# A change to a kernel

A Trainium2 kernel in raw Bass. Each change is traced through the code before it is run; then its result is given, and at the end why.

## The inputs

From the reference program:

~~~python
D_MODEL = 1024
BATCH = 1
SEQ = 512
DEPTH = 2
HEAD_DIM = 64
N_HEADS_A = D_MODEL // HEAD_DIM
WIDTH_A = N_HEADS_A * HEAD_DIM
N_Q_HEADS_B = D_MODEL // HEAD_DIM
N_KV_HEADS_B = 4
GROUP_B = N_Q_HEADS_B // N_KV_HEADS_B
WIDTH_B = N_Q_HEADS_B * HEAD_DIM
KV_WIDTH_B = N_KV_HEADS_B * HEAD_DIM
WINDOW = 128
Q_BLOCK = 128
ROT_DIM = HEAD_DIM // 4
ROPE_THETA = 500000.0
EPS = 1e-6
N_A_LAYERS = DEPTH // 2
N_B_LAYERS = DEPTH - N_A_LAYERS
DEPTH_2 = 1
D_MIX = D_MODEL
HG_HEADS = 4
HG_DK = 128
HG_DV = 128
HG_WIDTH = HG_HEADS * HG_DV
HG_CHUNK = 64
SA_HEADS = 4
SA_HEAD_DIM = 64
SA_WIDTH = SA_HEADS * SA_HEAD_DIM
IDX_HEADS = 8
IDX_DIM = 32
IDX_TOPK_MAX = 256
IDX_TOPK_DIV = 4
CV_WIDTH = D_MIX - HG_WIDTH - SA_WIDTH
CV_WIDTH_FILTER = 31
D_FF = 4 * D_MODEL
N_MOD = 6
NEG_BIG = -1e30
TINY = 1e-30
D_IN = sum(IN_SIZES)
_drawn_inputs = setup_inputs
def setup_inputs(seed=0):
    out = dict(first_inputs(seed))
    for name, value in second_inputs(seed + 1).items():
        if name != "x":
            out[name + "_2"] = value
    return out
def setup_inputs(seed=0):
    import zlib
    import numpy as np
    out = dict(_drawn_inputs(seed))
    spreads = {}
    factors = {'norm_a_g': 7.429,
     'b_forget': 4.405,
     'qnorm_a_g': 8.0,
     'knorm_a_g': 8.0,
     'kv_norm_g': 8.0,
     'knorm_b_g': 8.0,
     'norm_b_g': 8.0,
     'qnorm_b_g': 8.0,
     'sinks': 64.0,
     'norm_mix_w_2': 31.368,
     'hg_onorm_w_2': 64.0,
     'cv_b_2': 200.0,
     'cv_ln_w_2': 200.0,
     'cv_ln_b_2': 200.0,
     'ada_b_2': 7.212,
     'norm_mlp_w_2': 8.0,
     'cv_w_2': 12.502,
     'mlp_w1_2': 7.846,
     'mlp_w2_2': 7.245}
    for name, (base, spread) in spreads.items():
        noise = np.random.default_rng([zlib.crc32(name.encode()), seed]).standard_normal(out[name].shape)
        drawn = base * np.exp(spread * noise) if base else spread * noise
        out[name] = __import__('jax').numpy.asarray(drawn.astype(out[name].dtype))
    for name, factor in factors.items():
        out[name] = (out[name] * factor).astype(out[name].dtype)
    return out
~~~

## The kernel

This version passes the check below. Parts that the changes do not touch are left out, as marked.

~~~python
import math
import numpy as np
import concourse.bass as bass
from concourse import mybir
from contextlib import ExitStack
D = 1024
SEQ = 512
P = 128
KT = D // P
NQ = SEQ // P
DH = 64
WIDTH_A = 1024
EPS = 1e-6
SLOTS = 4
AHEAD = 3
# ... lines 16 to 20 left out
VEC = {}
# ... lines 22 to 25 left out
N_VEC = _at
# ... lines 27 to 37 left out
class Unit:
    def __init__(self, base, j=0, i=0, per=0):
        self.n = i * per + (base + j)
        self.slot = (base + j) % SLOTS
        self.of_slot = i * (per // SLOTS) + (base + j) // SLOTS
        self.of_pair = i * (per // 2) + (base + j) // 2
        self.bank = (base + j) % 2
        self.of_bank = i * (per // 2) + (base + j) // 2
def wait(eng, sem, value):
    if not isinstance(value, int) or value > 0:
        eng.wait_ge(sem, value)
# ... lines 49 to 67 left out
        self.eng, self.sem, self.base, self.here, self.i, self.per = eng, sem, 0, 0, 0, 0
# ... lines 69 to 73 left out
def repeated(eng, turns, body, link=None, first=0):
    start = link.here if link else 0
    body(first)
    if turns - first > 1:
        if link:
            per = link.here - start
            link.base += link.here - per
            link.here = 0
            link.per = per
            link.base -= per * first
            with eng.Fori(first + 1, turns) as i:
                link.i = i
                body(i)
                assert link.here == per or per == 0, (link.here, per)
            link.base += per * (turns - 1) + per
            link.here = 0
            link.i = link.per = 0
        else:
            with eng.Fori(first + 1, turns) as i:
                body(i)
def build(nc, a, out):
# ... lines 95 to 97 left out
    with ctx:
        def sb(name, shape, dt=f32):
            return ctx.enter_context(nc.sbuf_tensor(name, shape, dt))
        sems = {}
        def sem(name):
            counter, base = AFTER.get(name, (name, 0))
            if counter not in sems:
                sems[counter] = ctx.enter_context(nc.semaphore(counter))
            return sems[counter]
        def since(name):
            return AFTER.get(name, (name, 0))[1]
        def mark(name, count):
            return sem(name), count + since(name)
# ... lines 111 to 113 left out
        w32 = sb("w32", [P, 2, KT, P])
        wH, wL = sb("wH", [P, SLOTS, KT, P], f32r), sb("wL", [P, SLOTS, KT, P], f32r)
        adaw = sb("adaw", [P, 2, KT, P])
# ... lines 117 to 119 left out
        causal = band[:, 1, :]
        ones = sb("ones", [P, P])
# ... lines 122 to 128 stand in the diff
        sinkb = sb("sinkb", [P, 16])
        cs = sb("cs", [P, 2, SEQ])
# ... lines 131 to 140 left out
        qraw, kraw, vraw = sb("qraw", [P, SEQ]), sb("kraw", [P, SEQ]), sb("vraw", [P, SEQ])
# ... lines 142 to 151 left out
        vb = sb("vb", [P, 4, NQ, DH])
        kg, vg = kn, vp[:, :, 0:DH]
        c_dram = nc.dram_tensor("c_dram", [16, SEQ], f32).ap()
# ... lines 155 to 168 stand in the diff
        svp = vb[:, :, :, :].rearrange("p a b c -> p (a b c)").rearrange("p (q d) -> p q d", q=NQ)
        ca, cb, cth2 = [rms[:, 1, :], rinv[:, 1, :]], tmp, sq
# ... lines 171 to 187 left out
        S = [ctx.enter_context(nc.psum_tensor(f"S{n}", [P, SEQ], f32)) for n in range(2)]
        T = [ctx.enter_context(nc.psum_tensor(f"T{n}", [P, SEQ], f32)) for n in range(2)]
        O = ctx.enter_context(nc.psum_tensor("O", [P, SEQ], f32))
        N = ctx.enter_context(nc.psum_tensor("N", [P, SEQ], f32))
        w_here = [sem(f"w_here{n}") for n in range(2)]
        w_hi, w_lo, gemm_done = sem("w_hi"), sem("w_lo"), sem("gemm_done")
        UA, UOA, UKV, UB, UOB, UI, UH, UOM, UM = 1, 33, 41, 45, 61, 69, 82, 98, 106
        NU = UM + 4 * 16
        def cols(w, c):
            return w[0, :, bass.ds(c, P)].rearrange("(k p) n -> p k n", p=P)
        block = ctx.enter_context(nc.Block())
        A_AT = [0, P, 3 * P, 6 * P]
# ... lines 200 to 203 left out
        def _(sp):
            sp.dma_start(xin, a["x"][0].rearrange("(q p) d -> p q d", p=P)).then_inc(sem("x_here"), 16)
            for name, rows in VEC_ROWS:
                t = a[name]
                flat = t.rearrange("(r p) -> r p", p=P) if len(t.shape) == 1 else t.rearrange("a (r p) -> (a r) p", p=P)
                sp.dma_start(vecs[VEC[name]:VEC[name] + rows, :], flat).then_inc(sem("vec_here"), 16)
            for n, name in enumerate(["qnorm_a_g", "knorm_a_g", "qnorm_b_g", "knorm_b_g"]):
                t = a[name]
                col = t.rearrange("(p o) -> p o", o=1) if len(t.shape) == 1 else t.rearrange("o p -> p o")
                for half in range(2):
                    sp.dma_start(gains[half * DH:(half + 1) * DH, n:n + 1], col).then_inc(sem("vec_here"), 16)
            sp.dma_start(bfg[:, :], a["b_forget"].rearrange("o p -> p o")).then_inc(sem("vec_here"), 16)
            sp.dma_start(taps[:, :], a["cv_w_2"].rearrange("o t (c p) -> (o t c) p", p=P)).then_inc(sem("vec_here"), 16)
            sp.dma_start(sinkb[:, :], a["sinks"][0:1, :].partition_broadcast(P)).then_inc(sem("vec_here"), 16)
            sp.dma_start(posi[:, :], a["positions"].rearrange("(a s) -> a s", a=1).partition_broadcast(P)
                         ).then_inc(sem("pos_here"), 16)
# ... lines 220 to 244 stand in the diff
            def group_b(g):
# ... lines 246 to 259 stand in the diff
            def head(t):
                for j, c in enumerate((1, 0, 2, 3)):
                    load_unit(Unit(UH, j, t, 4), cols(wi, t * P + 512 * c))
            for t in range(4):
                head(t)
            for n in range(8):
                load_unit(Unit(UOM, n), cols(a["w_out_2"], n * P))
# ... lines 267 to 273 left out
            sp.wait_ge(sem("o_stored"), 16 * NQ)
        @block.gpsimd
        def _(pool):
            g = nc.gpsimd
            link = Link(pool, sem("pool_link"))
            g.memset(ones[:, :], 1.0).then_inc(sem("const"), 1)
# ... lines 280 to 300 left out
            def split_lo(u):
                pool.wait_ge(w_hi, u.n + 1)
                wait(pool, gemm_done, u.n - (SLOTS - 1))
                g.tensor_tensor(wL[:, u.slot], w32[:, u.slot % 2], wH[:, u.slot].bitcast(f32),
                                ALU.subtract).then_inc(w_lo, 1)
            def split_next(u):
                if u.n + AHEAD < NU:
                    split_lo(Unit(u.n + AHEAD))
# ... lines 309 to 340 stand in the diff
            link(g.iota(jj, pattern=[[0, P]], base=0, channel_multiplier=1),
# ... lines 342 to 371 left out
            def differences(t, steps):
                for step in steps:
# ... lines 374 to 380 left out
                    wait(pool, sem("h_x"), (t * 9 + (step - 1 if step > 1 else 0)) + since("h_x"))
                    if step == 1:
                        pool.wait_ge(sem("h_diff"), t * 9 + 1 + since("h_diff"))
                        whole = lambda x: x.rearrange("p (c k) -> p c k", c=4)
                        g.tensor_tensor(whole(dd[:, 1, :]), whole(gf)[:, :, P - 1:P].broadcast_to((P, 4, P)), whole(gf),
                                        ALU.subtract).then_inc(sem("h_diff"), 1)
# ... lines 387 to 394 left out
                    else:
                        g.tensor_tensor(d[:, :, 1, :], c[:, :, 1, :], mid, ALU.subtract).then_inc(sem("h_diff"), 1)
# ... lines 397 to 416 left out
        mm = nc.tensor.matmul
        v, s = nc.vector, nc.scalar
        def rsqrt_scalar(link, which, scale, taken, done):
            link(s.activation(rinv[:, which, :], N[:, :], ACT.Ln, bias=epsc[:, 0:1], scale=scale))
            s.activation(rms[:, which, :], N[:, :], ACT.Identity, bias=epsc[:, 0:1], scale=scale).then_inc(taken, 1)
# ... lines 422 to 431 left out
        def square(act, key, k, x_ready, before=0):
# ... lines 433 to 494 left out
        FIRST, SECOND = range(KT // 2), range(KT // 2, KT)
# ... lines 496 to 517 left out
        def take_logits(dve, ph, t, h, bias, blocks=range(NQ)):
            for q in blocks:
                w = (q + 1) * P
                dve.wait_ge(sem(f"{ph}_scores"), t * 8 + (4 * h + q + 1) + since(f"{ph}_scores"))
                if q == 0:
                    wait(dve, sem(f"{ph}_exps"), t * 8 + 4 * h + since(f"{ph}_exps"))
                v.memset(stat[:, h, 0, q:q + 1], 0.0)
                v.tensor_tensor_reduce(out=logits[:, A_AT[q]:A_AT[q] + w], in0=S[q % 2][:, 0:w], in1=bias(h, q),
                                       scale=-1.0, scalar=HUGE, op0=ALU.add, op1=ALU.min,
                                       accum_out=stat[:, h, 1, q:q + 1]).then_inc(sem(f"{ph}_logits"), 1)
# ... lines 528 to 535 left out
        def normalise(dve, link, ph, t, h):
            for q in range(NQ):
                w = (q + 1) * P
                dve.wait_ge(sem(f"{ph}_exps"), t * 8 + (4 * h + q + 1) + since(f"{ph}_exps"))
                link(v.reciprocal(stat[:, h, 3, q:q + 1], stat[:, h, 2, q:q + 1]))
                v.tensor_scalar(probs[:, A_AT[q]:A_AT[q] + w], probs[:, A_AT[q]:A_AT[q] + w],
                                stat[:, h, 3, q:q + 1], None, ALU.mult).then_inc(sem(f"{ph}_probs"), 1)
# ... lines 543 to 552 left out
        def take_turned(dve, ph, t, h):
            for kt in range(NQ):
                dve.wait_ge(sem(f"{ph}_pT"), t * 8 + (4 * h + kt + 1) + since(f"{ph}_pT"))
                if kt == 0:
                    wait(dve, sem(f"{ph}_o"), t * 2 + h + since(f"{ph}_o"))
                v.tensor_copy(probsT[:, AT_AT[kt]:AT_AT[kt] + SEQ - kt * P], T[kt % 2][:, 0:SEQ - kt * P]
                              ).then_inc(sem(f"{ph}_pT_out"), 1)
# ... lines 560 to 567 left out
        def raw_scalar(act, ph, n, which, u, dst, used):
            act.wait_ge(gemm_done, u.n + 1)
            if used is not None:
                wait(act, *used)
            s.activation(sq[:, which, :], G[u.bank][:, :], ACT.Square).then_inc(sem(f"{ph}_sq{which}"), 1)
            s.activation(dst[:, :], G[u.bank][:, :], ACT.Copy).then_inc(sem(f"{ph}_raw{which}"), 1)
        def sum_tensor(pe, ph, n, which, n_free):
# ... lines 575 to 577 left out
            mm(N[:, :], pair1[:, :], sq[:, which, :], start=True, stop=True).then_inc(sem(f"{ph}_sum{which}"), 1)
# ... lines 579 to 581 left out
        def normed_vector(dve, link, ph, n, which, src, dst, gain, used, done):
# ... lines 583 to 586 left out
            v.scalar_tensor_tensor(out=dst, in0=src[:, :], scalar=gains[:, gain:gain + 1], in1=rinv[:, which, :],
                                   op0=ALU.mult, op1=ALU.mult).then_inc(done, 1)
        def gate_vector(dve, ph, t, z, th, o_ready):
# ... lines 590 to 592 left out
            v.tensor_tensor(og[:, :], O[:, :], sg[:, :], ALU.mult).then_inc(sem(f"{ph}_gated"), 1)
# ... lines 594 to 597 left out
        def gated_high(act, ph, t, H):
            act.wait_ge(sem(f"{ph}_gated"), t + 1 + since(f"{ph}_gated"))
            s.activation(H[:, bass.ds(t, 1), :], og[:, :].unsqueeze(1), ACT.Copy).then_inc(sem(f"{ph}_gated_hi"), 1)
        def gated_low(dve, ph, t, H, L):
            dve.wait_ge(sem(f"{ph}_gated_hi"), t + 1 + since(f"{ph}_gated_hi"))
            v.tensor_tensor(L[:, bass.ds(t, 1), :], og[:, :].unsqueeze(1), H[:, bass.ds(t, 1), :].bitcast(f32),
                            ALU.subtract).then_inc(sem(f"{ph}_gated_lo"), 1)
        def add_output(dve, ph, unit, gate=None, key=None):
            for n in range(KT):
                u = unit(n)
                dve.wait_ge(gemm_done, u.n + 1)
                if gate is None:
                    v.tensor_tensor(xT[:, n, :], G[u.bank][:, :], xT[:, n, :], ALU.add).then_inc(sem(f"x_{ph}"), 1)
                else:
                    v.scalar_tensor_tensor(out=xT[:, n, :], in0=G[u.bank][:, :], scalar=modT[:, gate + n:gate + n + 1],
                                           in1=xT[:, n, :], op0=ALU.mult, op1=ALU.add).then_inc(sem(f"x_{ph}"), 1)
                if key and n:
# ... lines 615 to 627 stand in the diff
                pe.wait_ge(sem("b_q"), t + 1)
            wait(pe, sem("b_exps"), t * 8 + 4 * h)
            for q in range(NQ):
                at = [0, P, 0, 2 * P][q]
                w, k0 = B_W[q], max(q - 1, 0) * P
                mm(S[q // 2][:, at:at + w], qn[lo:hi, q * P:(q + 1) * P], kg[lo:hi, k0:k0 + w], start=True, stop=False)
# ... lines 634 to 644 left out
        def exps_b(act, t, h, head):
            act.wait_ge(sem("b_negmax"), t * 2 + (h + 1))
            wait(act, sem("b_pT"), t * 4 + 2 * h)
            for q in range(NQ):
                at = [0, P, 0, 2 * P][q]
# ... lines 650 to 670 left out
        def take_turned_b(dve, t, h):
            for n, w in ((0, 4), (1, 3)):
# ... lines 673 to 675 left out
                v.tensor_copy(probsT[:, n * 512:n * 512 + w * P], T[n][:, 0:w * P]).then_inc(sem("b_pT_out"), 1)
        def mix_b(pe, t, h):
            if h == 0:
                wait(pe, sem("b_gated"), t)
# ... lines 680 to 686 left out
        def _(pe):
# ... lines 688 to 697 left out
            nc.tensor.transpose(O[:, 192:254], taps[:, :], ident[0:62, 0:62]).then_inc(sem("vec_turned"), 1)
# ... lines 699 to 708 left out
            def pair_a(t, attend=True):
                def half(j, part, free):
                    gemm(pe, Unit(UA, j, t, 4), hi1, lo1, free, part=part)
                def attention(step, *args, **blocks):
                    if attend:
                        step(pe, "a", t - 1, *args, **blocks)
# ... lines 715 to 727 stand in the diff
                half(2, SECOND, None)
                if attend:
                    mix_values(pe, "a", t - 1, 0, v_a, mark("a_gated", t - 1))
                sum_tensor(pe, "a", t, 0, mark("a_sum1_taken", t))
                half(3, FIRST, mark("a_raw1", t + 1))
                attention(turn_probs, 1, blocks=(0, 1))
                sum_tensor(pe, "a", t, 1, mark("a_sum0_taken", t + 1))
                half(3, SECOND, None)
# ... lines 736 to 742 stand in the diff
            scores(pe, "a", 7, 0, True)
            scores(pe, "a", 7, 1, True)
            for h in range(2):
                turn_probs(pe, "a", 7, h)
                mix_values(pe, "a", 7, h, v_a, mark("a_gated", 7))
            for n in range(8):
# ... lines 749 to 755 stand in the diff
                     mark("lo_kv", 0) if n == 0 else None)
                if n in (1, 2):
                    sum_tensor(pe, "bk", 0, n - 1, mark("bk_sum0_taken", 1) if n == 2 else None)
                if n in (2, 3):
                    pe.wait_ge(sem("bk_normed"), n - 1)
                    pe.wait_ge(sem("bk_sum1_taken" if n == 2 else "bk_turn_taken"), 1)
                    mm(N[:, :], turnm[:, :], tmp[:, n - 2, :], start=True, stop=True).then_inc(sem("bk_turned"), 1)
# ... lines 763 to 769 left out
            def pair_b(t, attend, first):
                u0, u1, n = t["u"][0], t["u"][1], t["n"]
                free0 = mark("bv_raw", 1) if first else mark("b_raw0", n)
                free1 = mark("bv_raw", 2) if first else mark("b_zraw", n)
                gemm(pe, u0, hi2, lo2, free0, mark("lo_b", 0) if first else None, part=FIRST)
# ... lines 775 to 790 stand in the diff
                    turn_b(pe, n - 1, 1)
                    mix_b(pe, n - 1, 1)
            def group_b(g):
                static = isinstance(g, int)
                pair_b(dict(n=g * 2, u=(Unit(UB, 0, g, 4), Unit(UB, 1, g, 4)), gprev=g), not (static and g == 0), static and g == 0)
                pair_b(dict(n=g * 2 + 1, u=(Unit(UB, 2, g, 4), Unit(UB, 3, g, 4)), gprev=g + 1), True, False)
# ... lines 797 to 803 left out
            turn_b(pe, 7, 1)
            mix_b(pe, 7, 1)
# ... lines 806 to 813 stand in the diff
                     mark("lo_mix", 0) if n == 0 else None)
            gemm(pe, Unit(UI, 3), hi2, lo2, mark("i_raw", 2))
            pe.wait_ge(sem("i_raw"), 3)
            for q in range(NQ):
                last = nc.tensor.transpose(T[0][:, q * P:(q + 1) * P], vraw[:, q * P:(q + 1) * P], ident[:, :])
# ... lines 819 to 879 left out
            def sum_h(t):
# ... lines 881 to 884 left out
                mm(N[:, :], ones[:, :], sq[:, 0, :], start=True, stop=True).then_inc(sem("h_sum"), 1)
# ... lines 886 to 973 left out
        def _(act):
            link = Link(act, sem("act_link"))
            s.preload_act_table_set("natural_log_exp_and_others")
            def split_hi(u):
                act.wait_ge(w_here[u.slot % 2], u.of_pair * 16 + 16)
                wait(act, gemm_done, u.n - (SLOTS - 1))
                s.activation(wH[:, u.slot], w32[:, u.slot % 2], ACT.Copy).then_inc(w_hi, 1)
# ... lines 981 to 993 left out
            cond = vecT[:, VEC["c_2"]:VEC["c_2"] + KT]
            silu_scalar_1(act, link, "c", 0, cond, cth[:, :])
            silu_scalar_2(act, "c", 0, cth[:, :])
            act.wait_ge(gemm_done, 1)
# ... lines 998 to 1004 left out
            def load_c(t):
# ... lines 1006 to 1008 left out
                act.dma_start(cbias[:, :, :], c_dram[bass.ds(t * 2, 2), :].partition_broadcast(P)
                              ).then_inc(sem("c_here"), 16)
            def pair_a(t, attend=True):
                split_hi(Unit(UA + AHEAD, 0, t, 4))
                if attend:
# ... lines 1014 to 1019 stand in the diff
                if attend:
                    exps(act, "a", t - 1, 1)
                load_c(t)
                act.wait_ge(gemm_done, u.n + 1)
                wait(act, sem("a_vturn"), t)
                s.activation(vraw[:, :], G[u.bank][:, :], ACT.Copy).then_inc(sem("a_vraw"), 1)
# ... lines 1026 to 1029 left out
                act.wait_ge(gemm_done, u.n + 1)
                wait(act, sem("a_silu"), t)
                s.activation(zraw[:, :], G[u.bank][:, :], ACT.Copy).then_inc(sem("a_zraw"), 1)
# ... lines 1033 to 1042 left out
            repeated(act, 8, pair_a, link, first=1)
            exps(act, "a", 7, 0)
            exps(act, "a", 7, 1)
            gated_high(act, "a", 7, hi2)
# ... lines 1047 to 1052 stand in the diff
            norm_high(act, "kv")
            split_next(Unit(UKV, 0))
# ... lines 1055 to 1062 left out
            for n in range(2):
                u = Unit(UKV, 2 + n)
                act.wait_ge(gemm_done, u.n + 1)
                s.activation([vraw, zraw][n][:, :], G[u.bank][:, :], ACT.Copy).then_inc(sem("bv_raw"), 1)
# ... lines 1067 to 1076 left out
            def pair_b(n, u0, u1, ahead, attend):
                split_hi(ahead[0])
                if attend:
# ... lines 1080 to 1085 stand in the diff
                act.wait_ge(gemm_done, u1.n + 1)
                wait(act, sem("b_silu"), n)
                s.activation(zraw[:, :], G[u1.bank][:, :], ACT.Copy).then_inc(sem("b_zraw"), 1)
                act.wait_ge(sem("b_zraw"), n + 1)
                silu_scalar_1(act, link, "b", n, zraw[:, :], th[:, :])
                if attend:
                    gated_high(act, "b", n - 1, hi1)
                silu_scalar_2(act, "b", n, th[:, :])
# ... lines 1094 to 1115 left out
            def raw(n):
                u = Unit(UI, n)
                act.wait_ge(gemm_done, u.n + 1)
                if n == 3:
                    act.wait_ge(sem("lo_mix"), KT + since("lo_mix"))
                s.activation(places[n][0], G[u.bank][:, :], ACT.Copy, scale=places[n][1]).then_inc(sem("i_raw"), 1)
# ... lines 1122 to 1159 left out
            def attend_c():
                for n in range(4):
                    exps(act, "c", *divmod(n, 2))
                    terms(CONV_CUTS[n + 10], CONV_CUTS[n + 11])
                    if n >= 2:
                        act.wait_ge(sem("c_gated"), n - 1 + since("c_gated"))
                        s.activation(hi1[:, 2 + n, :], og[:, :], ACT.Copy).then_inc(sem("c_gated_hi"), 1)
# ... lines 1167 to 1208 left out
            def raw_h(t, j, dst, used):
                u = Unit(UH, j, t, 4)
                act.wait_ge(gemm_done, u.n + 1)
                wait(act, sem(used), t + since(used))
                s.activation(dst[:, :], G[u.bank][:, :], ACT.Copy).then_inc(sem(f"h_raw{j}"), 1)
            def norm_head(t):
                act.wait_ge(sem("h_o"), t + 1 + since("h_o"))
                wait(act, sem("h_normed"), t)
                s.activation(sq[:, 0, :], O[:, :], ACT.Square).then_inc(sem("h_sq"), 1)
                act.wait_ge(sem("h_sum"), t + 1 + since("h_sum"))
                rsqrt_scalar(link, 0, 1.0 / P, sem("h_meansq"), sem("h_root"))
            def gated_h(t):
                act.wait_ge(sem("h_gated"), t + 1 + since("h_gated"))
                s.activation(hi1[:, bass.ds(t, 1), :], og[:, :].unsqueeze(1), ACT.Copy).then_inc(sem("h_gated_hi"), 1)
            def conv_norm():
# ... lines 1224 to 1234 left out
                for k in range(2):
                    act.wait_ge(sem("cv_gated"), k + 1)
                    s.activation(hi1[:, 6 + k, :], cth2[:, k, :], ACT.Copy).then_inc(sem("cv_gated_hi"), 1)
# ... lines 1238 to 1253 left out
            def quarter(c, ahead=True):
                for n in range(16):
                    if n < 8:
                        u = Unit(UM, n, c, 16)
                        act.wait_ge(gemm_done, u.n + 1)
                        wait(act, sem("f_sq"), c * 8 + (n - 1))
                        s.activation(tmp[:, n % 2, :], G[u.bank][:, :], ACT.Relu).then_inc(sem("f_relu"), 1)
# ... lines 1261 to 1264 left out
                    if 1 <= n < 9:
                        wait(act, sem("f_sq"), c * 8 + n)
                        s.activation(hi1[:, n - 1, :], rms[:, (n - 1) % 2, :], ACT.Copy).then_inc(sem("f_hi"), 1)
# ... lines 1268 to 1271 left out
            for q in range(NQ):
                for half in range(2):
                    act.wait_ge(sem("y_turned"), 2 * q + half + 1)
                    s.activation(xin[:, q, half * 512:half * 512 + 512], T[half][:, :], ACT.Copy
                                 ).then_inc(sem("y_out"), 1)
                act.wait_ge(sem("y_out"), 2 * q + 2)
                act.dma_start(out[0, q * P:(q + 1) * P, :], xin[:, q, :]).then_inc(sem("o_stored"), 16)
# ... lines 1279 to 1284 stand in the diff
                v.tensor_copy(xT[:, k, :], T[k % 2][:, :]).then_inc(sem("x_copied"), 1)
                if k:
                    add_square(dve, "a", k - 1)
            add_square(dve, "a", KT - 1)
            dve.wait_ge(sem("vec_turned"), 1)
            link(v.tensor_copy(vecT[:, :], O[:, 0:N_VEC]), v.tensor_copy(invf[:, :], O[:, 128:129]),
# ... lines 1291 to 1297 left out
            if True:
# ... lines 1299 to 1301 left out
                for dst, quarter in ((sinb, 0.0), (cosb, 0.25)):
                    link(v.tensor_scalar(num.bitcast(i32), ang, 1.0 / TWO_PI, quarter, ALU.mult, ALU.add))
                    link(v.tensor_copy(t0, num.bitcast(i32)))
                    for n, part in enumerate(TURN_PARTS):
                        link(v.scalar_tensor_tensor(out=(dst[:, :]), in0=t0, scalar=-part, in1=ang if n == 0 else dst[:, :],
                                                    op0=ALU.mult, op1=ALU.add))
                    link(v.tensor_scalar(dst[:, :], dst[:, :], quarter * TWO_PI, PI_DOWN, ALU.add, ALU.min))
# ... lines 1309 to 1315 stand in the diff
            v.tensor_tensor_scan(fz[:, 3, :], fz[:, 0, :], fz[:, 2, :], 0.0, ALU.mult, ALU.add
# ... lines 1317 to 1335 stand in the diff
                dve.wait_ge(sem("a_vturn"), t + 1)
                v.tensor_copy(vp[:, :, :], T[0][:, :].rearrange("p (q d) -> p q d", q=NQ)).then_inc(sem("a_v"), 1)
                silu_vector_1(dve, "a", t, zraw[:, :], th[:, :])
# ... lines 1339 to 1347 stand in the diff
            norm_vector(dve, link, "kv")
            dve.wait_ge(sem("lo_kv"), KT + since("lo_kv"))
            norm_vector(dve, link, "b")
            dve.wait_ge(sem("sines"), 2)
            def rotate(n, which, src, dst, ph, rot_ready, done):
# ... lines 1353 to 1355 left out
                v.tensor_tensor(dst, tmp2[:, 0, :], tmp2[:, 1, :], ALU.add).then_inc(done, 1)
            for n in range(2):
                normed_vector(dve, link, "bk", 0, n, [qraw, kraw][n], tmp[:, n, :], 3, mark("lo_b", KT), sem("bk_normed"))
# ... lines 1359 to 1361 left out
            for n in range(2):
                dve.wait_ge(sem("bv_turn"), n + 1)
                v.tensor_copy(vb[:, 2 * n:2 * n + 2, :, :].rearrange("p g q d -> p q g d"),
                              T[0][:, :].rearrange("p (q g d) -> p q g d", q=NQ, g=2)).then_inc(sem("bv_out"), 1)
            def load_group(g, scores_used, o_used):
                wait(dve, sem("b_scores"), scores_used)
                if isinstance(g, int) and g == 0:
                    dve.wait_ge(sem("kd_here"), 16 * 8)
                    dve.wait_ge(sem("bv_out"), 2)
# ... lines 1371 to 1377 stand in the diff
                    maxima_b(dve, link, n - 1, 1, n * 2 - 1)
                    take_turned_b(dve, n - 1, 0)
                dve.wait_ge(sem("b_root0"), n + 1)
                rsqrt_vector(link, 0)
                v.scalar_tensor_tensor(out=qraw[:, :], in0=qraw[:, :], scalar=gains[:, 2:3], in1=rinv[:, 0, :],
                                       op0=ALU.mult, op1=ALU.mult).then_inc(sem("b_normed"), 1)
                dve.wait_ge(sem("b_normed"), n + 1)
# ... lines 1385 to 1390 stand in the diff
                    take_turned_b(dve, n - 1, 1)
                silu_vector_1(dve, "b", n, zraw[:, :], th[:, :])
                if attend:
                    gate_vector(dve, "b", n - 1, None, None, mark("b_o", 2 * n))
                    gated_low(dve, "b", n - 1, hi1, lo1)
                silu_vector_2(dve, "b", n, zraw[:, :], th[:, :], mark("b_gated", n))
                if g is not None:
# ... lines 1398 to 1405 stand in the diff
            normalise_b(dve, link, 7, 0)
# ... lines 1407 to 1413 left out
            dve.wait_ge(sem("ada_done"), 48)
# ... lines 1415 to 1434 left out
            def index_score(q, h):
                n, w = 8 * q - 8 + h, (q + 1) * P
                part = sel[:, A_AT[q]:A_AT[q] + w]
                dve.wait_ge(sem("i_relu"), n + 1)
                relu = [th, sg][n % 2][:, 0:w]
                if h == 0:
                    v.tensor_scalar(part, relu, iwp[:, q, h:h + 1], None, ALU.mult).then_inc(sem("i_acc"), 1)
                else:
                    wait(dve, sem("i_acc"), n)
                    v.scalar_tensor_tensor(out=part, in0=relu, scalar=iwp[:, q, h:h + 1], in1=part, op0=ALU.mult,
                                           op1=ALU.add).then_inc(sem("i_acc"), 1)
            for q in range(1, NQ):
                for h in range(8):
                    index_score(q, h)
                part = sel[:, A_AT[q]:A_AT[q] + (q + 1) * P]
# ... lines 1450 to 1465 left out
            for n in range(4):
# ... lines 1467 to 1472 left out
                if n % 2:
# ... lines 1474 to 1477 left out
                    v.tensor_copy(og[:, :], O[:, :]).then_inc(sem("c_gated"), 1)
                    dve.wait_ge(sem("c_gated_hi"), t + 1 + since("c_gated_hi"))
                    v.tensor_tensor(lo1[:, 4 + t, :], og[:, :], hi1[:, 4 + t, :].bitcast(f32), ALU.subtract).then_inc(sem("c_gated_lo"), 1)
            def conv_norm():
                dve.wait_ge(sem("conv_sum"), 1)
                for k in range(2):
                    v.scalar_tensor_tensor(out=cacc[:, k, :], in0=N[:, :], scalar=-1.0 / 256, in1=cacc[:, k, :],
                                           op0=ALU.mult, op1=ALU.add).then_inc(sem("conv_centred"), 1)
# ... lines 1486 to 1624 left out
~~~

## The check

Each version is built for the chip and then run in the instruction-level simulator with its race detector on. The run must end, and the outputs must be finite and agree with the reference within bounds. A version can fail by a data race, a semaphore race, a deadlock, NaN or inf, wrong values, a read of memory that it has not written, or a refusal by the build. The simulator fills memory that was never written with NaN and refuses most reads of bytes that still belong to an earlier tile.

## Change 1, to the kernel above

~~~diff
--- before.py
+++ after.py
@@ -122,7 +122,8 @@
         pair1 = sb("pair1", [P, P])
         turnm = sb("turnm", [P, P])
         epsc = sb("epsc", [P, 1])
-        vecs = sb("vecs", [N_VEC, P])
+        cin = sb("cin", [P, 2 * P])
+        vecs, taps = cin[0:N_VEC, 0:P], cin[0:62, P:2 * P]
         vecT = sb("vecT", [P, N_VEC])
         gains = sb("gains", [P, 4])
         bfg = sb("bfg", [16, 1])
@@ -155,14 +156,16 @@
         row = sb("row", [1, P])
         modT = sb("modT", [P, 48])
         gainm = sb("gainm", [P, 16])
-        cact, cth = sb("cact", [P, KT]), sb("cth", [P, KT])
-        taps = sb("taps", [62, P])
+        cth = sb("cth", [P, KT])
+        cact = cin[:, :].rearrange("p (k m) -> p k m", k=KT)
         tapT = sb("tapT", [P, 62])
         iqT = cs
         ik4 = qraw
         iwp = sb("iwp", [P, NQ, 8])
         best = sb("best", [P, 2, 8])
         flat = adaw[:, :, :, :].rearrange("p a k n -> p (a k n)")
+        adak = flat.rearrange("p (k n) -> p k n", k=KT)
+        ada_part = vb[:, 0:2, :, :].rearrange("p a b c -> p (a b c)")
         sel = flat[:, 0:1280]
         restart = flat[:, 1280:1792]
         sqT, skT, svT = cbias, kd[:, 0:2, :], kd[:, 2:4, :]
@@ -220,25 +223,23 @@
             def load_unit(u, src):
                 wait(sp, w_lo, u.n - 1)
                 sp.dma_start(w32[:, u.slot % 2], src).then_inc(w_here[u.slot % 2], 16)
-            def load_ada(e, slot):
-                wait(sp, sem("ada_done"), e - 1)
-                sp.dma_start(adaw[:, slot], cols(a["ada_w_2"], e * P)).then_inc(sem(f"ada_here{slot}"), 16)
-            def ada_two(e):
-                load_ada(e, 0)
-                load_ada(e + 1, 1)
+            def load_ada(step):
+                wait(sp, sem("ada_summed"), step)
+                sp.dma_start(adak, a["ada_w_2"][0, :, bass.ds(step * 256, 256)].rearrange("(k p) n -> p k n", p=P)
+                             ).then_inc(sem("ada_here"), 16)
             wa, wb = a["w_in_a"], a["w_in_b"]
             load_unit(Unit(0), cols(wa, 3 * WIDTH_A))
             def pair_a(t):
                 for j, c in enumerate([0, WIDTH_A, 2 * WIDTH_A, 3 * WIDTH_A + 16]):
                     load_unit(Unit(UA, j, t, 4), cols(wa, t * P + c))
-                    if j in (1, 3) and not (isinstance(t, int) and t == 0):
-                        ada_two(4 * t - (4 if j == 1 else 2))
+                    if j == 1 and not (isinstance(t, int) and t == 0):
+                        load_ada(t - 1)
             pair_a(0)
             repeated(sp, 8, pair_a, first=1)
             for n in range(8):
                 load_unit(Unit(UOA, n), cols(a["w_out_a"], n * P))
-                if n in (0, 3):
-                    ada_two(28 if n == 0 else 30)
+                if n == 2:
+                    load_ada(7)
             wkv = a["w_kv"].rearrange("(o k) n -> o k n", o=1)
             for n in range(4):
                 load_unit(Unit(UKV, n), cols(wkv, n * P))
@@ -246,14 +247,14 @@
                 for p in range(2):
                     for j, c in enumerate([0, D]):
                         load_unit(Unit(UB, 2 * p + j, g, 4), cols(wb, g * (2 * P) + (p * P + c)))
-                        if j == 0 and not (isinstance(g, int) and g == 0):
-                            ada_two(g * 4 + (28 + 2 * p))
+                        if j == 1 or p or not (isinstance(g, int) and g == 0):
+                            load_ada(g * 4 + (7 + 2 * p + j))
             group_b(0)
             repeated(sp, 4, group_b, first=1)
             for n in range(8):
                 load_unit(Unit(UOB, n), cols(a["w_out_b"], n * P))
-                if n in (0, 2):
-                    ada_two(44 + n)
+                if n == 0:
+                    load_ada(23)
             wi = a["w_in_2"]
             for n, c in enumerate(I_COLUMNS):
                 load_unit(Unit(UI, n), cols(wi, c))
@@ -309,32 +310,12 @@
             for n in range(AHEAD):
                 split_lo(Unit(n))
             split_next(Unit(0))
-            def fold_two(e, of_slot):
-                for slot in range(2):
-                    pool.wait_ge(sem(f"ada_here{slot}"), of_slot * 16 + 16)
-                    w = adaw[:, slot]
-                    link(g.tensor_tensor(w, w, cact[:, :].unsqueeze(2).broadcast_to((P, KT, P)), ALU.mult))
-                    link(g.tensor_tensor(w[:, 0:4, :], w[:, 0:4, :], w[:, 4:8, :], ALU.add))
-                    link(g.tensor_tensor(w[:, 0:2, :], w[:, 0:2, :], w[:, 2:4, :], ALU.add))
-                    g.tensor_tensor(w[:, 0, :], w[:, 0, :], w[:, 1, :], ALU.add).then_inc(sem("ada_folded"), 1)
-            def pair(t):
-                for j in range(4):
-                    split_lo(Unit(UA + AHEAD, j, t, 4))
-                    if j == 1 and isinstance(t, int) and t == 0:
-                        pool.wait_ge(sem("c_silu"), 1)
-                    if j % 2:
-                        fold_two(4 * t + (j - 1), 2 * t + j // 2)
-            repeated(pool, 8, pair, link)
+            pool.wait_ge(w_lo, UA + AHEAD + 32)
             for n in range(8):
                 split_next(Unit(UOA, n))
             for n in range(4):
                 split_next(Unit(UKV, n))
-            def group(t):
-                for j in range(4):
-                    split_lo(Unit(UB + AHEAD, j, t, 4))
-                    if j % 2:
-                        fold_two(4 * t + (32 + j - 1), 2 * t + (16 + j // 2))
-            repeated(pool, 4, group, link)
+            pool.wait_ge(w_lo, UB + AHEAD + 16)
             for n in range(8):
                 split_next(Unit(UOB, n))
             pool.wait_ge(sem("ada_done"), 48)
@@ -615,13 +596,23 @@
                     add_square(dve, key, n - 1)
             if key:
                 add_square(dve, key, KT - 1)
-        def ada(pe, e, slot):
-            pe.wait_ge(sem("ada_folded"), e + 1)
-            mm(T[1][:, bass.ds(384 + e, 1)], adaw[:, slot, 0, :], ones[:, 0:1], start=True, stop=True
-               ).then_inc(sem("ada_done"), 1)
-        def ada_two(pe, e):
-            for slot in range(2):
-                ada(pe, e + slot, slot)
+        def ada_sums(pe, step, bank, at):
+            pe.wait_ge(sem("ada_here"), step * 16 + 16)
+            for i in range(2):
+                for j in range(4):
+                    k = 2 * j + i
+                    last = mm(bank[32 * j:32 * j + 32, at:at + 256], cact[:, k, :], adak[:, k, :], start=(i == 0),
+                              stop=(i == 1))
+            last.then_inc(sem("ada_summed"), 1)
+        def ada_take(act, summed, done, bank, part):
+            act.wait_ge(sem("ada_summed"), summed)
+            wait(act, sem("ada_done"), done)
+            s.activation(part, bank, ACT.Copy).then_inc(sem("ada_taken"), 1)
+        def ada_turn(pe, step, taken, part):
+            pe.wait_ge(sem("ada_taken"), taken)
+            for b in range(2):
+                mm(T[1][:, bass.ds(384 + 2 * step + b, 1)], part[:, b * P:(b + 1) * P], ones[:, 0:1], start=True, stop=True
+                   ).then_inc(sem("ada_done"), 1)
         def scores_b(pe, t, h):
             lo, hi = h * DH, (h + 1) * DH
             if h == 0:
@@ -715,13 +706,17 @@
                 for part, blocks in ((FIRST, (0, 1)), (SECOND, (2, 3))):
                     half(0, part, mark("a_vraw", t))
                     attention(scores, 0, True, blocks=blocks)
+                    if attend and part is FIRST:
+                        pe.wait_ge(sem("c_silu"), 1)
+                        wait(pe, *mark("a_gated", t - 1))
+                        ada_sums(pe, t - 1, O, 0)
                 free = mark("a_zraw", t) if attend else mark("f_raw", 1)
                 half(1, FIRST, free)
                 attention(scores, 1, True, blocks=(0, 1))
                 half(1, SECOND, free)
                 attention(scores, 1, True, blocks=(2, 3))
                 if attend:
-                    ada_two(pe, 4 * t - 2)
+                    ada_turn(pe, t - 1, t, ada_part[:, 0:256])
                 attention(turn_probs, 0, blocks=(0, 1))
                 half(2, FIRST, mark("a_raw0", t + 1))
                 attention(turn_probs, 0, blocks=(2, 3))
@@ -736,7 +731,6 @@
                 attention(turn_probs, 1, blocks=(2, 3))
                 if attend:
                     mix_values(pe, "a", t - 1, 1, v_a, mark("a_gated", t - 1))
-                ada_two(pe, 4 * t)
                 turn_v(t)
             pair_a(0, False)
             repeated(pe, 8, pair_a, first=1)
@@ -749,7 +743,9 @@
                 gemm(pe, Unit(UOA, n), hi2, lo2, mark("x_a", n - 1) if n > 1 else [mark("a_vraw", 8), mark("a_zraw", 8)][n],
                      mark("a_gated_lo", 0) if n == 0 else None)
                 if n == 1:
-                    ada_two(pe, 30)
+                    ada_sums(pe, 7, T[0], 0)
+                if n == 3:
+                    ada_turn(pe, 7, 8, ada_part[:, 0:256])
             norm_tensor(pe, "kv")
             for n in range(4):
                 gemm(pe, Unit(UKV, n), hi1, lo1, [mark("x_a", 7), mark("x_a", 8), mark("bk_raw0", 1), mark("bk_raw1", 1)][n],
@@ -775,16 +771,21 @@
                 if attend:
                     pe.wait_ge(sem("b_kg"), t["gprev"])
                     scores_b(pe, n - 1, 0)
+                wait(pe, sem("b_gated"), n - 1)
+                ada_sums(pe, 2 * n + 8, O, 0)
                 gemm(pe, u0, hi2, lo2, None, mark("lo_b", 0) if first else None, part=SECOND)
                 gemm(pe, u1, hi2, lo2, free1, part=FIRST)
+                ada_sums(pe, 2 * n + 9, O, 256)
                 sum_tensor(pe, "b", n, 0, mark("bk_turn_taken", 2) if first else mark("b_turn_taken", n))
                 if attend:
                     scores_b(pe, n - 1, 1)
-                    ada_two(pe, 30 + 2 * n)
                     turn_b(pe, n - 1, 0)
                 gemm(pe, u1, hi2, lo2, None, part=SECOND)
+                pe.wait_ge(sem("ada_taken"), n + 9)
                 if attend:
                     mix_b(pe, n - 1, 0)
+                for i in range(2):
+                    ada_turn(pe, 2 * n + (8 + i), n + 9, kraw[:, 256 * i:256 * i + 256])
                 pe.wait_ge(sem("b_normed"), n + 1)
                 mm(N[:, :], turnm[:, :], qraw[:, :], start=True, stop=True).then_inc(sem("b_turned"), 1)
                 if attend:
@@ -806,8 +807,6 @@
             for n in range(8):
                 gemm(pe, Unit(UOB, n), hi1, lo1, mark("x_b", n - 1) if n > 1 else [mark("b_raw0", 8), mark("b_zraw", 8)][n],
                      mark("b_gated_lo", 0) if n == 0 else None)
-                if n == 2:
-                    ada_two(pe, 46)
             norm_tensor(pe, "mix")
             for n in range(3):
                 gemm(pe, Unit(UI, n), hi2, lo2, [mark("x_b", 7), mark("x_b", 8), mark("i_raw", 1)][n],
@@ -1014,6 +1013,8 @@
                     exps(act, "a", t - 1, 0)
                 raw_scalar(act, "a", t, 0, Unit(UA, 0, t, 4), qraw, mark("a_qk", t * 2))
                 split_hi(Unit(UA + AHEAD, 1, t, 4))
+                if attend:
+                    ada_take(act, t, t * 2 - 2, O[:, 0:256], ada_part[:, 0:256])
                 raw_scalar(act, "a", t, 1, Unit(UA, 1, t, 4), kraw, mark("a_qk", t * 2))
                 split_hi(Unit(UA + AHEAD, 2, t, 4))
                 u = Unit(UA, 2, t, 4)
@@ -1047,6 +1048,8 @@
             for n in range(9):
                 if n < 8:
                     split_next(Unit(UOA, n))
+                if n == 1:
+                    ada_take(act, 8, 14, T[0][:, 0:256], ada_part[:, 0:256])
                 if n:
                     square(act, "kv", n - 1, sem("x_a"))
             norm_scalar(act, link, "kv")
@@ -1080,6 +1083,7 @@
                     exps_b(act, n - 1, 0, n * 2 - 2)
                 raw_scalar(act, "b", n, 0, u0, qraw, mark("b_q", n))
                 root_scalar(act, link, "b", n, 0)
+                ada_take(act, 2 * n + 10, 4 * n + 16, O[:, :], kraw[:, :])
                 split_hi(ahead[1])
                 if attend:
                     exps_b(act, n - 1, 1, n * 2 - 1)
@@ -1279,6 +1283,11 @@
         @block.vector
         def _(dve):
             link = Link(dve, sem("dve_link"))
+            def split_lo(u):
+                dve.wait_ge(w_hi, u.n + 1)
+                wait(dve, gemm_done, u.n - (SLOTS - 1))
+                v.tensor_tensor(wL[:, u.slot], w32[:, u.slot % 2], wH[:, u.slot].bitcast(f32),
+                                ALU.subtract).then_inc(w_lo, 1)
             cond = vecT[:, VEC["c_2"]:VEC["c_2"] + KT]
             for k in range(KT):
                 dve.wait_ge(sem("x_turned"), k + 1)
@@ -1309,7 +1318,8 @@
                     link(v.tensor_scalar(dst[:, :], dst[:, :], -PI_DOWN, None, ALU.max))
             v.memset(stat[:, 0, 0, 0:1], 0.0).then_inc(sem("angles"), 1)
             dve.wait_ge(sem("c_sigmoid"), 1)
-            v.tensor_tensor(cact[:, :], cond, cth[:, :], ALU.mult).then_inc(sem("c_silu"), 1)
+            link(v.memset(cin[:, :], 0.0))
+            v.tensor_tensor(cact[:, :, 0], cond, cth[:, :], ALU.mult).then_inc(sem("c_silu"), 1)
             dve.wait_ge(sem("f_ln"), 1)
             link(v.tensor_scalar(fz[:, 1, :], fz[:, 0, :], 0.0, None, ALU.min))
             link(v.tensor_tensor(fz[:, 2, :], fz[:, 3, :], fz[:, 1, :], ALU.subtract), v.memset(fz[:, 0, :], 1.0))
@@ -1317,19 +1327,37 @@
                                  ).then_inc(sem("c_ready"), 1)
             def c_bias(h, q):
                 return cbias[:, h, 0:(q + 1) * P]
-            def attend_a(t):
+            def attend_a(t, ahead):
                 dve.wait_ge(sem("c_here"), t * 16 + 16)
                 take_logits(dve, "a", t, 0, c_bias)
                 take_logits(dve, "a", t, 1, c_bias, (0, 1))
                 normalise(dve, link, "a", t, 0)
+                split_lo(ahead)
                 take_logits(dve, "a", t, 1, c_bias, (2, 3))
                 take_turned(dve, "a", t, 0)
+            def attend_a_2(t):
                 normalise(dve, link, "a", t, 1)
                 take_turned(dve, "a", t, 1)
+            def take_last_a():
+                dve.wait_ge(sem("c_here"), 8 * 16)
+                take_logits(dve, "a", 7, 0, c_bias)
+                take_logits(dve, "a", 7, 1, c_bias, (0, 1))
+                normalise(dve, link, "a", 7, 0)
+                take_logits(dve, "a", 7, 1, c_bias, (2, 3))
+                take_turned(dve, "a", 7, 0)
+                attend_a_2(7)
             def pair_a(t, attend=True):
-                if attend:
-                    attend_a(t - 1)
+                ahead = [Unit(UA + AHEAD, j, t, 4) for j in range(4)]
+                split_lo(ahead[0])
+                if attend:
+                    attend_a(t - 1, ahead[1])
+                else:
+                    split_lo(ahead[1])
+                split_lo(ahead[2])
+                if attend:
+                    attend_a_2(t - 1)
                 normed_vector(dve, link, "a", t, 0, qraw, qn[:, :], 0, mark("a_scores", t * 8), sem("a_qk"))
+                split_lo(ahead[3])
                 normed_vector(dve, link, "a", t, 1, kraw, kn[:, :], 1, mark("a_scores", t * 8), sem("a_qk"))
                 if attend:
                     gate_vector(dve, "a", t - 1, None, None, mark("a_o", 2 * t))
@@ -1339,9 +1367,10 @@
                 if attend:
                     gated_low(dve, "a", t - 1, hi2, lo2)
                 silu_vector_2(dve, "a", t, zraw[:, :], th[:, :], mark("a_gated", t))
+            dve.wait_ge(w_lo, UA + AHEAD)
             pair_a(0, False)
             repeated(dve, 8, pair_a, link, first=1)
-            attend_a(7)
+            take_last_a()
             gate_vector(dve, "a", 7, None, None, mark("a_o", 16))
             gated_low(dve, "a", 7, hi2, lo2)
             add_output(dve, "a", lambda n: Unit(UOA, n), key="kv")
@@ -1371,7 +1400,8 @@
                 v.tensor_copy(kg[:, :].unsqueeze(1), kd[:, bass.ds(g, 1), :])
                 wait(dve, sem("b_o"), o_used)
                 v.tensor_copy(vg.unsqueeze(1), vb[:, bass.ds(g, 1), :, :]).then_inc(sem("b_kg"), 1)
-            def pair_b(n, attend, g=None):
+            def pair_b(n, attend, ahead, g=None):
+                split_lo(ahead[0])
                 if attend:
                     maxima_b(dve, link, n - 1, 0, n * 2 - 2)
                     normalise_b(dve, link, n - 1, 0)
@@ -1385,6 +1415,7 @@
                 link(v.tensor_tensor(tmp2[:, 1, :], qraw[:, :], cosb[:, :], ALU.mult))
                 if attend:
                     normalise_b(dve, link, n - 1, 1)
+                split_lo(ahead[1])
                 wait(dve, sem("b_scores"), n * 2)
                 rotate(n, 0, qraw[:, :], qn[:, :], "b", mark("b_turned", n + 1), sem("b_q"))
                 if attend:
@@ -1398,8 +1429,9 @@
                     load_group(g, n * 2, n * 2)
             def group_b(g):
                 first = isinstance(g, int) and g == 0
-                pair_b(g * 2, not first, g)
-                pair_b(g * 2 + 1, True)
+                pair_b(g * 2, not first, [Unit(UB + AHEAD, j, g, 4) for j in (0, 1)], g)
+                pair_b(g * 2 + 1, True, [Unit(UB + AHEAD, j, g, 4) for j in (2, 3)])
+            dve.wait_ge(w_lo, UB + AHEAD)
             group_b(0)
             repeated(dve, 4, group_b, link, first=1)
             maxima_b(dve, link, 7, 0, 14)
~~~

### Trace

1. Inventory, in diff order.
   - `cin` [P,256] replaces `vecs` and `taps`. `cact` becomes `cin` viewed [P,8,32]. `adak` is all of `adaw` as [P,8,256]. `ada_part` is 512 floats of `vb`.
   - SP: `load_ada(step)` loads 256 columns, waits `ada_summed`, adds to `ada_here`.
   - Pool: `fold_two` and the splits of the A and B loops go. Two `w_lo` waits come in (36 and 64).
   - PE: `ada_sums` writes four quadrants of O (or T[0]). `ada_turn` writes T[1] columns 384 onward.
   - ACT: `ada_take` copies O or T[0] into `ada_part` or `kraw`.
   - DVE: own `split_lo`, `memset(cin)`, strided `cact` write, attention split in two, splits in `pair_a` and `pair_b`.

2. Shapes and space. `cin` takes 1024 bytes per partition. `vecs` 512, `taps` 512 and `cact` 32 are dropped, so space shrinks by 32. `flat` holds 2·8·128 = 2048 = 8·256 floats, and `vb[:, 0:2]` holds 2·4·64 = 512.

3. Is the arithmetic the same? `cact[:, k, :]` is [P,32] with silu(c) in column 0 and zeros elsewhere. Quadrant j takes k=2j with start, then k=2j+1. Row 32j then holds two of eight partial sums, and the other rows are written with zeros. `ada_turn` contracts all 128 rows with ones, giving the full sum for 128 outputs. Columns 384+2·step+b for steps 0..23 cover 384..431.

4. Accumulation flags. The Trainium skill's PSUM page says `first_mm` clears bits over the bank and the quadrants written. The order is i outer, j inner, so each quadrant's start precedes its own add, and other quadrants are untouched. The second `ada_sums(..., O, 256)` starts after the columns 0:256 are complete; only bits clear, data stays.

5. Are output partitions 96:128 legal? The skill's TensorE page lists start partitions 0/32/64/96 for column tiles, with M=32. fp32 operands on both sides. A builder restriction on 96 is not visible, so some risk remains.

6. `memset(cin)` against the transposes. `taps` is transposed with `.then_inc(sem("vec_turned"), 1)`, and matmul-class instructions complete in order. DVE ran `dve.wait_ge(sem("vec_turned"), 1)` earlier. The transpose of `vecs` is in left-out lines; the DVE copy `O[:, 0:N_VEC]` behind the same wait indicates that it is covered. `cond` lies in `vecT`, so the memset does not wipe it. `link(...)` orders memset before the `cact` write.

7. Step counts. SP loads t-1 for t=1..7 (0..6), then 7 at UOA n==2. Group g loads g·4+7+2p+j, without 7 at g=0, giving 8..22; then 23. PE sums 0..6, 7, then 2n+8 and 2n+9 for n=0..7, giving 8..23. `ada_done` ends at 24·2=48, which Pool and DVE wait for.

8. `adak` reuse. Load `step` waits `ada_summed >= step`, incremented by the last reading matmul. One DMA is in flight, so `step*16+16` cannot be met by a mix. `sel` reuses `flat` only after 48.

9. `ada_part` and `ada_taken`. In A, `ada_take(t, t*2-2)`: at t=1 ada_done 0, at t=4 6, at t=7 12; each equals the turns of earlier steps. Count t is what `ada_turn(t-1, t)` waits. Step 7: summed 8, done 14, taken 8. In B: summed 2n+10, done 4n+16, taken n+9; at n=0 these are 10, 16, 9 and at n=7 24, 44, 16. All agree.

10. O in A. `mark("a_gated", t-1)` is reached by the gate of t-2 in DVE pair t-1. Mixing for t-1 comes after `ada_turn`, which waits `ada_taken`. At t=1, `c_silu` follows the vector copies out of O in DVE order. This holds.

11. O in B. `b_gated` n-1 counts the gate of n-2. Pairs 0 and 1 have value ≤0: pair 0 mixes nothing, and its `ada_taken` wait of 9 protects O for pair 1. `mix_b(n-1,0)` comes after `ada_taken` n+9.

12. T[1] and T[0]. `ada_turn` in B stands after `mix_b(n-1,0)` and before `turn_b(n-1,1)`. Could DVE still read T[1]? The body of `mix_b` past its first wait is left out; it consumes `probsT`, which the `b_pT_out` copies produce, but that wait is unseen. T[0] for step 7 follows `mix_values(7,1)` and the UOA gemm, whose `a_gated_lo` wait follows DVE's last read of T[0].

13. `kraw` and `vb`. PE waits `bk_normed` 2 before the B loop, so ACT's write after `ada_summed` 10 follows DVE's reading of `kraw`. DVE writes `vb` after `bv_turn`, and those transposes follow `ada_turn(7)` on PE.

14. Handover of `w_lo`. Pool splits 0..3, DVE waits 4. DVE splits 4+4t+j, 4..35; Pool waits 36. Pool splits 36..47; DVE waits 48 and splits 48..63; Pool waits 64. Each transfer is ordered, so no count mixes two engines.

15. Deadlock in A, middle pair t. `ahead[0]`=4t+4 needs gemm_done 4t+1 (pair t-1). `ahead[1]`=4t+5 needs 4t+2: `half(0, SECOND)`, ahead of any logit still untaken. `ahead[2]`=4t+6 needs 4t+3: `half(1, SECOND)`, before `turn_probs` 0. `ahead[3]`=4t+7 needs 4t+4: `half(2, SECOND)`, before the sum that the first norm waits for. Unit 4t+7 is loaded behind `load_ada(t)`, which waits for summed t, done early in pair t. PE's half 3 needs unit 4t+4, split first. At t=0 the same order works without attention; at t=7 unit 35 is loaded before `load_ada(7)`.

16. Deadlock in B, pair n. DVE opens with unit UB+2n+3. SP loads it behind `load_ada(2n+9)`, which waits for PE's sum 2n+8. Does that sum need DVE pair n? PE has before it: u0 FIRST, `scores_b(n-1,0)` with `b_kg`, `b_q` and `b_exps` (n-1)·8, and `b_gated` n-1, all from pair n-1 or older. No cycle. `ahead[1]`=UB+2n+4 is loaded behind `load_ada(2n+10)`, which needs sum 2n+9. That comes after u1 FIRST, free on `b_zraw` n, again without DVE pair n. ACT's `ada_take` sits before `split_hi(ahead[1])` and needs the same sum.

17. UOA. ACT's take at n==1 needs PE past gemm UOA 1, whose `hi2` came from `gated_high` before the loop and whose units were split ahead. PE gemms 2 and 3 need `x_a` from DVE, not this take. No cycle.

18. Removed waits: Pool's `c_silu` and `ada_here` waits now stand on PE. Pool's write of `adaw` vanished, so no partner is missing.

19. Forecast: no fault found. The riskiest access is O shared by sums, ACT copies and head mixing, closed by `pe.wait_ge(sem("ada_taken"), n + 9)` and the `b_gated` wait. Residual risk lies in the partition-96 outputs and left-out waits. It should pass.

Verdict before the run: it passes the check (chance of passing: 80 in 100).

### Result

The version passed the check. It also gave the right result on a Trainium2 chip.

## Why change 1 passed

A near version failed with a data race:

~~~text
PsumBankConflict: PSUM bank conflict (core 0): Activation READ(O) and the earlier PE WRITE(O) both use PSUM bank 6, partitions 0-31, and nothing orders them: the earlier instruction is PE instruction #1658 and engine Activation is only synchronized with PE instructions through #1641.
Prior Instruction I-2476 :  PE Matmult out=[dt.float32@O_set+256:[[512, 32], [1, 256]]] in=[dt.float32@adaw_set+256:[[2048, 128], [1, 256]], dt.float32@cin_set+32:[[256, 128], [1, 32]]] start_tensor_calc=False stop_tensor_calc=True tile_size=(128, 32) tile_position=(0, 0) 
[cut]
~~~

From that version to this one (the hunks that bear on the fault; 4 others are left out):

~~~diff
--- before.py
+++ after.py
@@ -605,10 +605,10 @@
                               stop=(i == 1))
             last.then_inc(sem("ada_summed"), 1)
-        def ada_take(act, step, bank, at, part):
-            act.wait_ge(sem("ada_summed"), step + 1)
-            wait(act, sem("ada_done"), step * 2 - 2)
-            s.activation(part, bank[:, at:at + 256], ACT.Copy).then_inc(sem("ada_taken"), 1)
-        def ada_turn(pe, step, part):
-            pe.wait_ge(sem("ada_taken"), step + 1)
+        def ada_take(act, summed, done, bank, part):
+            act.wait_ge(sem("ada_summed"), summed)
+            wait(act, sem("ada_done"), done)
+            s.activation(part, bank, ACT.Copy).then_inc(sem("ada_taken"), 1)
+        def ada_turn(pe, step, taken, part):
+            pe.wait_ge(sem("ada_taken"), taken)
             for b in range(2):
                 mm(T[1][:, bass.ds(384 + 2 * step + b, 1)], part[:, b * P:(b + 1) * P], ones[:, 0:1], start=True, stop=True
@@ -782,8 +782,9 @@
                     turn_b(pe, n - 1, 0)
                 gemm(pe, u1, hi2, lo2, None, part=SECOND)
+                pe.wait_ge(sem("ada_taken"), n + 9)
+                if attend:
+                    mix_b(pe, n - 1, 0)
                 for i in range(2):
-                    ada_turn(pe, 2 * n + (8 + i), kraw[:, 256 * i:256 * i + 256])
-                if attend:
-                    mix_b(pe, n - 1, 0)
+                    ada_turn(pe, 2 * n + (8 + i), n + 9, kraw[:, 256 * i:256 * i + 256])
                 pe.wait_ge(sem("b_normed"), n + 1)
                 mm(N[:, :], turnm[:, :], qraw[:, :], start=True, stop=True).then_inc(sem("b_turned"), 1)
@@ -1082,7 +1083,6 @@
                     exps_b(act, n - 1, 0, n * 2 - 2)
                 raw_scalar(act, "b", n, 0, u0, qraw, mark("b_q", n))
-                ada_take(act, 2 * n + 8, O, 0, kraw[:, 0:256])
                 root_scalar(act, link, "b", n, 0)
-                ada_take(act, 2 * n + 9, O, 256, kraw[:, 256:512])
+                ada_take(act, 2 * n + 10, 4 * n + 16, O[:, :], kraw[:, :])
                 split_hi(ahead[1])
                 if attend:
~~~

The easiest break was bank O in the B loop. PE fills columns 0:256 with `ada_sums(pe, 2 * n + 8, O, 0)` and, after some `gemm` work, columns 256:512 with `ada_sums(pe, 2 * n + 9, O, 256)`. Both halves lie in one bank and the same four quadrants. By the Trainium skill's PSUM page, two engines may not touch one bank and quadrant at once, even at disjoint columns.

The near version copied the first half with `ada_take(act, 2 * n + 8, O, 0, kraw[:, 0:256])`, after `ada_summed` 2n+9 only, so the second sum could still be writing. Its message shows this: the PE write is at `O_set+256`, with `adaw_set+256` and `cin_set+32`, which is k=1, the closing matmul of quadrant 0 in the second sum. ACT was synchronized only through #1641, against #1658. The message does not print the ACT instruction; the first take is likely.

This version makes one take, `ada_take(act, 2 * n + 10, 4 * n + 16, O[:, :], kraw[:, :])`. Its `act.wait_ge(sem("ada_summed"), summed)` covers both sums. On the other side, `pe.wait_ge(sem("ada_taken"), n + 9)` holds back `mix_b`, which now runs ahead of both turns, and every later write to O until the copy is complete.

The trace in hindsight. The forecast was right. Step 9 decided it: its B counts, 10, 16, 9 at n=0 and 24, 44, 16 at n=7, recount correctly, and the first number of each set is the wait that keeps ACT off O until both sums are done. Step 9 used it only as count bookkeeping. The trace never asked whether ACT could read columns 0:256 while PE wrote 256:512, and step 19 credited the `ada_taken` and `b_gated` waits alone, which guard the other direction. Step 5's doubt about outputs at partition 96 is settled by the build and the chip run. Steps 6, 12 and 13 leaned partly on left-out lines (the `vecs` transposes, the body of `mix_b`, the `bv_turn` transposes); the pass shows no race there in the simulator but does not display those lines.

To carry over. When a change lets PE fill one PSUM bank in two column pieces that another engine copies out, check for each piece sharing a copy's bank and quadrants that either the copy waits for it or PE's write of it waits for the copy, and that PE's next write to the copy's bank and quadrants waits for the copy.
